# A change to a kernel

A Trainium2 kernel in Tile for eight cores. Each change is traced through the code before it is run; then its result is given, and at the end why.

## The inputs

From the reference program:

~~~python
D_MODEL = 1024
BATCH = 1
SEQ = 256
DEPTH = 2
N_A = DEPTH // 2
N_B = DEPTH - N_A
GLA_HEADS = 4
GLA_KD = D_MODEL // 2
GLA_VD = D_MODEL
GLA_DK = GLA_KD // GLA_HEADS
GLA_DV = GLA_VD // GLA_HEADS
GLA_RANK = 16
GLA_TAU = 16.0
GLA_CHUNK = 64
FOX_HEADS = 16
FOX_HEAD_DIM = 64
FOX_WIDTH = FOX_HEADS * FOX_HEAD_DIM
FOX_BLOCK = 128
D_FF = 2816
PLE_DIM = 256
LN_EPS = 1e-5
DEEPNORM_ALPHA = (2 * DEPTH) ** 0.25
DEEPNORM_BETA = (8 * DEPTH) ** -0.25
kernel_name = "yoco_gla_fox_macaron_deepnorm"
_drawn_inputs = setup_float32
def setup_float32(seed: int = 0) -> dict:
    key = jax.random.key(0)
    ks = jax.random.split(key, 32)
    f32 = jnp.float32
    def nrm(k, shape, fan_in, scale=1.0):
        return jax.random.normal(k, shape, f32) * (scale * fan_in ** -0.5)
    def gain(k, shape):
        return 1.0 + 0.02 * jax.random.normal(k, shape, f32)
    def bias(k, shape):
        return 0.02 * jax.random.normal(k, shape, f32)
    gla_in_width = 2 * GLA_KD + 2 * GLA_VD + GLA_RANK
    return {
        "x": jax.random.normal(ks[0], (BATCH, SEQ, D_MODEL), f32),
        "p": jax.random.normal(ks[1], (DEPTH, BATCH, SEQ, PLE_DIM), f32),
        "ffn1_w_in": nrm(ks[2], (DEPTH, D_MODEL, 2 * D_FF), D_MODEL),
        "ffn1_w_out": nrm(ks[3], (DEPTH, D_FF, D_MODEL), D_FF, DEEPNORM_BETA),
        "ln1_g": gain(ks[4], (DEPTH, D_MODEL)),
        "ln1_b": bias(ks[5], (DEPTH, D_MODEL)),
        "gla_w_in": nrm(ks[6], (N_A, D_MODEL, gla_in_width), D_MODEL),
        "gla_w_a2": nrm(ks[7], (N_A, GLA_RANK, GLA_KD), GLA_RANK),
        "gla_b_a": bias(ks[8], (N_A, GLA_KD)),
        "gla_gn_g": gain(ks[9], (N_A, GLA_VD)),
        "gla_gn_b": bias(ks[10], (N_A, GLA_VD)),
        "gla_w_o": nrm(ks[11], (N_A, GLA_VD, D_MODEL), GLA_VD, DEEPNORM_BETA),
        "fox_w_kvf": nrm(ks[12], (D_MODEL, 2 * FOX_WIDTH + FOX_HEADS), D_MODEL),
        "fox_b_f": 2.0 + 2.0 * jax.random.uniform(ks[13], (FOX_HEADS,), f32),
        "fox_w_in": nrm(ks[14], (N_B, D_MODEL, 2 * FOX_WIDTH), D_MODEL),
        "fox_w_o": nrm(ks[15], (N_B, FOX_WIDTH, D_MODEL), FOX_WIDTH, DEEPNORM_BETA),
        "ln2_g": gain(ks[16], (DEPTH, D_MODEL)),
        "ln2_b": bias(ks[17], (DEPTH, D_MODEL)),
        "ffn2_w_in": nrm(ks[18], (DEPTH, D_MODEL, 2 * D_FF), D_MODEL),
        "ffn2_w_out": nrm(ks[19], (DEPTH, D_FF, D_MODEL), D_FF, DEEPNORM_BETA),
        "ple_w_gate": nrm(ks[20], (DEPTH, D_MODEL, D_MODEL), D_MODEL),
        "ple_w_proj": nrm(ks[21], (DEPTH, PLE_DIM, D_MODEL), PLE_DIM, DEEPNORM_BETA),
        "ln3_g": gain(ks[22], (DEPTH, D_MODEL)),
        "ln3_b": bias(ks[23], (DEPTH, D_MODEL)),
    }
def setup_float32(seed=0):
    import zlib
    import numpy as np
    out = dict(_drawn_inputs(seed))
    spreads = {}
    factors = {'gla_w_a2': 2.913,
     'gla_b_a': 8.0,
     'gla_gn_g': 26.735,
     'gla_gn_b': 27.406,
     'fox_b_f': 30.576}
    for name, (base, spread) in spreads.items():
        noise = np.random.default_rng([zlib.crc32(name.encode()), seed]).standard_normal(out[name].shape)
        drawn = base * np.exp(spread * noise) if base else spread * noise
        out[name] = __import__('jax').numpy.asarray(drawn.astype(out[name].dtype))
    for name, factor in factors.items():
        out[name] = (out[name] * factor).astype(out[name].dtype)
    return out
def setup_inputs():
    return {k: jnp.asarray(v).astype(jnp.bfloat16) for k, v in setup_float32(0).items()}
~~~

## The kernel

This version passes the check below.

~~~python
import heapq
from concourse import mybir
import concourse.bass as bass
from concourse.masks import make_identity, make_lower_triangular, make_upper_triangular
G = [list(range(8))]
AF = mybir.ActivationFunctionType
OP = mybir.AluOpType
BF = mybir.dt.bfloat16
F32 = mybir.dt.float32
I32 = mybir.dt.int32
CORES = ("core_a", "core_b", "hbm")
ALPHA = 4.0 ** 0.25
EPS = 1e-5
NEG = -1.0e9
OFF = 5.5
SETL, SETS = "natural_log_exp_and_others", "silu_and_others"
def input_shard_spec():
    return {
        "ffn1_w_out": (None, CORES, None),
        "ffn2_w_out": (None, CORES, None),
        "gla_w_o": (None, CORES, None),
        "fox_w_o": (None, CORES, None),
        "gla_gn_g": (None, CORES),
        "gla_gn_b": (None, CORES),
        "ple_w_gate": (None, None, CORES),
        "ple_w_proj": (None, None, CORES),
    }
class Kernel:
    def __init__(self, tc, ins, outs):
        self.tc, self.nc, self.ins, self.out = tc, tc.nc, ins, outs[0]
    def load(self, eng, out, in_):
        ins = eng.dma_start(out=out, in_=in_)
        lst = self.loads
        if eng is self.nc.sync and self.window and len(lst) >= self.window:
            self.tc.add_manual_dep(
                ins.ins, lst[-self.window].ins.name,
                mybir.DependencyInfo(mybir.DependencyClass.Sync, mybir.DependencyReason.DATA),
                reason="load window")
        if eng is self.nc.sync:
            lst.append(ins)
        return ins
    def load_ffn(self, name, l, w, wo):
        nc, ins = self.nc, self.ins
        src = ins[name + "_w_in"][l].rearrange("(p k) n -> p k n", p=128)
        for k in range(0, 8, 2):
            self.load(nc.sync, w[:, k:k + 2, 0, 0:352], src[:, k:k + 2, bass.ds(self.pS * 352, 352)])
            self.load(nc.sync, w[:, k:k + 2, 1, 0:352], src[:, k:k + 2, bass.ds(self.pS * 352 + 2816, 352)])
        so = ins[name + "_w_out"][l]
        for b in range(2):
            self.load(nc.sync, wo[:, b, :], so[b * 128:(b + 1) * 128, :])
        self.load(nc.sync, wo[0:96, 2, :], so[256:352, :])
    def build(self):
        tc, nc, ins = self.tc, self.nc, self.ins
        self.loads, self.window = [], 8
        with tc.sbuf_pool(name="const", bufs=1) as cp, tc.sbuf_pool(name="work", bufs=2) as wp, \
                tc.psum_pool(name="psum", bufs=1) as pp:
            self.cp, self.wp, self.pp = cp, wp, pp
            T = lambda shape, dt, name: cp.tile(shape, dt, name=name)
            self.pS = nc.sync.partition_id()
            x_sb = [self.sb([128, 1024], BF, "part", h) for h in range(2)]
            for h in range(2):
                nc.scalar.dma_start(out=x_sb[h][:], in_=ins["x"][0, h * 128:(h + 1) * 128, :])
            self.ffw, self.ffo = {}, {}
            for key in ("10", "20", "11", "21"):
                self.ffw[key] = T([128, 8, 2, 352], BF, f"ffw{key}")
                self.ffo[key] = T([128, 3, 1024], BF, f"ffo{key}")
            self.load_ffn("ffn1", 0, self.ffw["10"], self.ffo["10"])
            self.lnp = T([128, 3, 2, 2, 8], BF, "lnp")
            for i in range(3):
                for j, s in enumerate("gb"):
                    nc.scalar.dma_start(out=self.lnp[:, i, j, :, :], in_=ins[f"ln{i+1}_{s}"].rearrange("l (p k) -> p l k", p=128))
            gw = ins["gla_w_in"][0].rearrange("(p k) n -> p k n", p=128)
            self.wa = T([128, 8, 16], BF, "wa")
            self.load(nc.sync, self.wa[:], gw[:, :, 3072:3088])
            self.wa2 = T([16, 128], BF, "wa2")
            self.ba = T([1, 128], BF, "ba")
            hS = self.pS // 2
            self.load(nc.sync, self.wa2[0:16, :], ins["gla_w_a2"][0][:, bass.ds(hS * 128, 128)])
            self.load(nc.sync, self.ba[:], ins["gla_b_a"][:, bass.ds(hS * 128, 128)])
            self.gn = T([128, 2], BF, "gn")
            self.load(nc.sync, self.gn[:, 0:1], ins["gla_gn_g"].rearrange("o p -> p o"))
            self.load(nc.sync, self.gn[:, 1:2], ins["gla_gn_b"].rearrange("o p -> p o"))
            self.window = 4
            self.gq = T([128, 8, 128], BF, "gq")
            self.gk = T([128, 8, 128], BF, "gk")
            self.gr = T([128, 8, 128], BF, "gr")
            self.gv = T([128, 8, 256], BF, "gv")
            self.load(nc.sync, self.gr[:], gw[:, :, bass.ds(self.pS * 128 + 2048, 128)])
            self.load(nc.sync, self.gq[:], gw[:, :, bass.ds(hS * 128, 128)])
            self.load(nc.sync, self.gk[:], gw[:, :, bass.ds(hS * 128 + 512, 128)])
            for k in range(0, 8, 4):
                self.load(nc.sync, self.gv[:, k:k + 4], gw[:, k:k + 4, bass.ds(hS * 256 + 1024, 256)])
            self.gwo = T([128, 1024], BF, "gwo")
            self.load(nc.sync, self.gwo[:], ins["gla_w_o"][0])
            self.wgate = T([128, 2, 1024], BF, "wgate")
            self.wproj = T([128, 2, 256], BF, "wproj")
            self.p_sb = T([128, 2, 2, 256], BF, "p_sb")
            self.load(nc.sync, self.p_sb[:].rearrange("t l h n -> t (l h) n"), ins["p"].rearrange("l o (h t) n -> t (l o h) n", t=128))
            self.load(nc.sync, self.wproj[:], ins["ple_w_proj"].rearrange("l (p k) n -> p l (k n)", p=128))
            self.load(nc.sync, self.wgate[:, 0], ins["ple_w_gate"][0].rearrange("(p k) n -> p (k n)", p=128))
            self.load_ffn("ffn2", 0, self.ffw["20"], self.ffo["20"])
            fk = ins["fox_w_kvf"].rearrange("(p k) n -> p k n", p=128)
            fi = ins["fox_w_in"][0].rearrange("(p k) n -> p k n", p=128)
            self.fk = T([128, 8, 128], BF, "fk")
            self.fv = T([128, 8, 130], BF, "fv")
            self.fq = T([128, 8, 128], BF, "fq")
            self.fg = T([128, 8, 128], BF, "fg")
            self.fwo = T([128, 1024], BF, "fwo")
            self.bfr = T([128, 2], BF, "bfr")
            self.load(nc.sync, self.fv[:, :, 128:130], fk[:, :, bass.ds(self.pS * 2 + 2048, 2)])
            self.load(nc.sync, self.fv[:, :, 0:128], fk[:, :, bass.ds(self.pS * 128 + 1024, 128)])
            self.load(nc.sync, self.fk[:], fk[:, :, bass.ds(self.pS * 128, 128)])
            self.load(nc.sync, self.bfr[:], ins["fox_b_f"][bass.ds(self.pS * 2, 2)].unsqueeze(0).to_broadcast([128, 2]))
            self.load_ffn("ffn1", 1, self.ffw["11"], self.ffo["11"])
            self.load(nc.sync, self.fq[:], fi[:, :, bass.ds(self.pS * 128, 128)])
            self.load(nc.sync, self.fg[:], fi[:, :, bass.ds(self.pS * 128 + 1024, 128)])
            self.load(nc.sync, self.fwo[:], ins["fox_w_o"][0])
            self.load(nc.sync, self.wgate[:, 1], ins["ple_w_gate"][1].rearrange("(p k) n -> p (k n)", p=128))
            self.load_ffn("ffn2", 1, self.ffw["21"], self.ffo["21"])
            self.pV = nc.vector.partition_id()
            self.pT = nc.tensor.partition_id()
            warm = T([128, 512], BF, "warm")
            nc.vector.memset(warm[:], 0.0)
            self.ident = T([128, 128], BF, "ident")
            make_identity(nc, self.ident[:])
            self.ident2 = T([128, 3, 128], BF, "ident2")
            identf = T([128, 128], F32, "identf")
            nc.vector.tensor_copy(identf[:], self.ident[:])
            hi = float(1.4140625)
            nc.vector.tensor_scalar(self.ident2[:, 0, :], identf[:], hi, None, op0=OP.mult)
            nc.vector.tensor_scalar(self.ident2[:, 1, :], identf[:], ALPHA - hi, None, op0=OP.mult)
            nc.vector.tensor_scalar(self.ident2[:, 2, :], identf[:], 0.5, None, op0=OP.mult)
            self.own = T([128, 2, 128], BF, "own")
            nc.vector.memset(self.own[:], 0.0)
            nc.vector.tensor_copy(self.own[:, bass.ds(self.pV // 4, 1), :], self.ident2[:, 2:3, :])
            self.sel = T([128, 16], BF, "sel")
            self.selw = T([128, 4, 16], F32, "selw")
            iv = identf[:].rearrange("p (j t) -> p j t", t=16)
            nc.vector.tensor_tensor(self.selw[:], iv[:, 0:4, :], iv[:, 4:8, :], op=OP.add)
            nc.vector.tensor_tensor(self.selw[:, 0:2, :], self.selw[:, 0:2, :], self.selw[:, 2:4, :], op=OP.add)
            nc.vector.tensor_tensor(self.sel[:], self.selw[:, 0, :], self.selw[:, 1, :], op=OP.add)
            self.ones = T([128, 128], BF, "ones")
            nc.vector.memset(self.ones[:], 1.0 / 1024.0)
            self.one = T([1, 128], BF, "one")
            nc.vector.memset(self.one[:], 1.0)
            self.eps = T([128, 1], F32, "eps")
            nc.vector.memset(self.eps[:], EPS)
            self.zeros = T([128, 64], BF, "zeros")
            nc.vector.memset(self.zeros[:], 0.0)
            self.tri = T([128, 256], BF, "tri")
            nc.gpsimd.memset(self.tri[:], 1.0)
            nc.gpsimd.affine_select(out=self.tri[:, 0:128], in_=self.tri[:, 0:128], compare_op=OP.is_ge, fill=0.0,
                                    base=0, pattern=[[1, 128]], channel_multiplier=-1)
            self.neg = T([128, 128], BF, "neg")
            nc.gpsimd.memset(self.neg[:], 0.0)
            nc.gpsimd.affine_select(out=self.neg[:], in_=self.neg[:], compare_op=OP.is_ge, fill=NEG,
                                    base=0, pattern=[[-1, 128]], channel_multiplier=1)
            self.rmask = T([128, 128], F32, "rmask")
            nc.gpsimd.memset(self.rmask[:], 1.0)
            nc.gpsimd.memset(self.rmask[:, 0:1], 0.0)
            nc.gpsimd.memset(self.rmask[:, 64:65], 0.0)
            self.jV = (self.pV % 2) * 128
            self.lnf = T([128, 3, 2, 2, 8], F32, "lnf")
            nc.vector.tensor_scalar(self.lnf[:, :, 0], self.lnp[:, :, 0], 0.375, None, op0=OP.mult)
            nc.vector.tensor_copy(self.lnf[:, :, 1], self.lnp[:, :, 1])
            self.gnf = T([128, 2], F32, "gnf")
            self.bff = T([128, 2], F32, "bff")
            self.a2a = [[T([128, 1024], BF, f"a2a{s}_{h}") for h in range(2)] for s in range(6)]
            self.ag = [[T([128, 8, 128], BF, f"ag{s}_{h}") for h in range(2)] for s in range(6)]
            shared = [t[:] for s in range(6) for h in range(2) for t in (self.a2a[s][h], self.ag[s][h])]
            self.kT = T([128, 256], BF, "kT")
            self.vS = [T([128, 128], BF, f"vS{h}") for h in range(2)]
            self.nl = T([128, 2, 2, 2], BF, "nl")
            self.fl = T([128, 2, 2], F32, "fl")
            self.gstate = T([128, 256], BF, "gstate")
            self.wz = T([128, 8, 128], BF, "wz")
            self.stage = [0, 0]
            E = mybir.EngineType
            with tc.collective(replica_groups=G, shared_outs=shared, sems=24) as cc:
                self.cc = cc
                with tc.manual_schedule(engines={E.PE, E.Activation, E.DVE, E.Pool}):
                    nc.scalar.preload_act_table_set(SETS)
                    wps = self.ps([128, 512], F32, "warmp", "T")
                    for i in range(7):
                        nc.tensor.matmul(wps[:], warm[:, 0:128], warm[:], start=True, stop=True)
                    self.x0 = []
                    self.xown = [None, None]
                    for h in range(2):
                        x0 = T([128, 8, 128], BF, f"x0T{h}")
                        for k4 in range(2):
                            ps = self.ps([128, 4, 128], BF, "xtp", f"{'XZ'[k4]}{h}")
                            for k in range(4):
                                nc.tensor.transpose(ps[:, k, :], x_sb[h][:, k4 * 4 + k::8], self.ident[:])
                            if k4 == 0:
                                nc.vector.tensor_copy(x0[:, 0:4, :], ps[:])
                            else:
                                nc.scalar.copy(x0[:, 4:8, :], ps[:])
                        xo = T([128, 16, 8], BF, f"xown{h}")
                        nc.vector.tensor_copy(xo[:].rearrange("p t k -> p k t"), x0[:, :, bass.ds(self.pV * 16, 16)])
                        self.x0.append(x0)
                        self.xown[h] = xo
                    self.xs = [(lambda k, h=h: self.x0[h][:, k, :]) for h in range(2)]
                    self.merge([self.half(0), self.half(1), self.prep()], [0.0, OFF + 1.9, 6.0])
    def merge(self, gens, starts):
        q = [(s, i) for i, s in enumerate(starts)]
        heapq.heapify(q)
        while q:
            t, i = heapq.heappop(q)
            try:
                dt = next(gens[i])
                heapq.heappush(q, (t + dt, i))
            except StopIteration:
                pass
    def prep(self):
        nc = self.nc
        nc.gpsimd.tensor_copy(self.gnf[:], self.gn[:])
        nc.gpsimd.tensor_copy(self.bff[:], self.bfr[:])
        tp = self.ps([16, 8, 128], BF, "wtp", "T")
        for k in range(8):
            nc.tensor.transpose(tp[:, k, :], self.wa[:, k, :], self.ident[:])
        waT = self.sb([16, 8, 128], BF, "waT", 0)
        nc.vector.tensor_copy(waT[:], tp[:])
        yield 0.8
        for z in range(2):
            wp = self.ps([128, 4, 128], F32, "wzp", "T")
            for k in range(4):
                nc.tensor.matmul(wp[:, k, :], waT[:, z * 4 + k, :], self.wa2[0:16, :], start=True, stop=True)
            nc.scalar.copy(self.wz[:, z * 4:z * 4 + 4, :], wp[:])
            yield 0.8
    def half(self, h):
        yield from self.ffn(h, "10", first=True)
        if h == 1:
            self.nc.scalar.preload_act_table_set(SETL)
        yield from self.reduce_ln(h, 0, 0, 0)
        yield from self.gla(h)
        if h == 1:
            self.nc.scalar.preload_act_table_set(SETS)
        yield from self.reduce_ln(h, 1, 1, 0)
        yield from self.ffn(h, "20", ple=0)
        yield from self.reduce_ln(h, 2, 2, 0)
        yield from self.ffn(h, "11", kvf=True)
        yield from self.reduce_ln(h, 3, 0, 1)
        yield from self.fox(h)
        if h == 1:
            self.nc.scalar.preload_act_table_set(SETS)
        yield from self.reduce_ln(h, 4, 1, 1)
        yield from self.ffn(h, "21", ple=1)
        yield from self.reduce_ln(h, 5, 2, 1)
        yield from self.store(h)
    def ps(self, shape, dt, name, tag):
        return self.pp.tile(shape, dt, name=name, tag=tag, bufs=1)
    def sb(self, shape, dt, name, h):
        return self.wp.tile(shape, dt, name=name, tag=name + f"_{h}", bufs=1)
    def ffn(self, h, key, ple=None, first=False, kvf=False):
        nc = self.nc
        w, wo, xs = self.ffw[key], self.ffo[key], self.xs[h]
        sil, hT = [None] * 3, [None] * 3
        M = (128, 128, 96)
        sil = [self.sb([128, 128], F32, f"sil{b}", h) for b in range(3)]
        hT = [self.sb([128, 128], BF, f"hT{b}", h) for b in range(3)]
        def up(ps, j, b, k, start, stop):
            c = slice(b * 128, b * 128 + M[b])
            nc.tensor.matmul(ps[0:M[b], j, :], w[:, k, 0, c], xs(k), start=start, stop=False)
            nc.tensor.matmul(ps[0:M[b], j + 1, :], w[:, k, 1, c], xs(k), start=False, stop=stop)
        def act(ps, j, b):
            m = M[b]
            nc.scalar.activation(sil[b][0:m], ps[0:m, j, :], AF.Silu)
            nc.vector.scalar_tensor_tensor(hT[b][0:m], sil[b][0:m], 0.5, ps[0:m, j + 1, :], op0=OP.mult, op1=OP.mult)
        if first and h == 0:
            X = self.ps([128, 4, 128], F32, "ffx", f"X{h}")
            Z = self.ps([128, 2, 128], F32, "ffz", f"Z{h}")
            for k in range(8):
                up(Z, 0, 1, k, k == 0, k == 7)
                for b in ((0, 2) if k < 7 else (2, 0)):
                    up(X, b, b, k, k + b == 0, k == 7 and b == 0)
                if k % 2:
                    yield 1.0
            act(Z, 0, 1)
            act(X, 0, 0)
            yield 0.6
            act(X, 2, 2)
            order = (1, 0, 2)
        else:
            for b in range(3):
                ps = self.ps([128, 2, 128], F32, "ffx", f"{'XZX'[b]}{h}")
                for k in range(8):
                    up(ps, 0, b, k, k == 0, k == 7)
                act(ps, 0, b)
                yield 0.9
            order = (0, 1, 2)
        if ple is not None:
            pl = self.ple(h, ple)
            yield 0.3
        if kvf:
            self.kvf_f(h)
        Y = [self.ps([128, 512], F32, f"Y{n}", f"Y{n}") for n in range(2)]
        for i, b in enumerate(order):
            if i == 2 and ple is not None:
                for n in range(2):
                    nc.tensor.matmul(Y[n][:, bass.ds((self.pT % 4) * 128, 128)], self.own[:, n, :], pl[:], start=False, stop=False)
            for n in range(2):
                nc.tensor.matmul(Y[n][:], hT[b][0:M[b]], wo[0:M[b], b, n * 512:(n + 1) * 512], start=(i == 0), stop=(i == 2))
            yield 0.45
        if kvf and h == 1:
            nc.scalar.preload_act_table_set(SETL)
        yield from self.evac_send(h, Y)
        if kvf:
            self.kvf(h)
    def ple(self, h, l):
        nc = self.nc
        xs = self.xs[h]
        pT = self.sb([128, 2, 128], BF, "pT", h)
        tp = self.ps([128, 2, 128], BF, "ptp", "T")
        for kb in range(2):
            nc.tensor.transpose(tp[:, kb, :], self.p_sb[:, l, h, kb::2], self.ident[:])
        nc.vector.tensor_copy(pT[:], tp[:])
        zp = self.ps([128, 2, 128], F32, "zp", "T")
        for k in range(8):
            nc.tensor.matmul(zp[:, 0, :], xs(k), self.wgate[:, l, k * 128:(k + 1) * 128], start=(k == 0), stop=(k == 7))
        for kb in range(2):
            nc.tensor.matmul(zp[:, 1, :], pT[:, kb, :], self.wproj[:, l, kb * 128:(kb + 1) * 128], start=(kb == 0), stop=(kb == 1))
        th = self.sb([128, 128], F32, "plth", h)
        nc.scalar.activation(th[:], zp[:, 0, :], AF.Tanh, scale=0.5)
        pl = self.sb([128, 128], BF, "pl", h)
        nc.vector.scalar_tensor_tensor(pl[:], th[:], 1.0, zp[:, 1, :], op0=OP.add, op1=OP.mult)
        return pl
    def evac_send(self, h, Y):
        nc, cc = self.nc, self.cc
        s = self.stage[h]
        part = self.sb([128, 1024], BF, f"part", h)
        nc.vector.tensor_copy(part[:, 0:512], Y[0][:])
        nc.scalar.copy(part[:, 512:1024], Y[1][:])
        sem = cc.sems[(s * 2 + h) * 2]
        recv = self.a2a[s][h]
        n = cc.remote_dma_broadcast_einops(recv[:], part[:], remote_sem=sem, rearrange="R (S t) f -> S (R t) f")
        cc.wait_inc(sem, n, acquire=[recv[:]])
        yield 0.6
    def reduce_ln(self, h, s, i, l):
        nc, cc = self.nc, self.cc
        recv = self.a2a[s][h]
        S = self.ps([128, 160], F32, "lnS", "S")
        xo = self.xown[h][:].rearrange("p t k -> p (t k)")
        nc.tensor.matmul(S[:, 0:128], self.ident2[:, 0, :], xo, start=True, stop=False)
        nc.tensor.matmul(S[:, 0:128], self.ident2[:, 1, :], xo, start=False, stop=False)
        yield 1.4
        for k in range(8):
            nc.tensor.matmul(S[:, k:128:8], recv[:, k::8], self.sel[:], start=False, stop=(k == 7))
        yield 0.3
        rr = self.sb([128, 2, 128], BF, "rr", h)
        nc.vector.tensor_copy(rr[:, 0, :], S[:, 0:128])
        nc.vector.tensor_tensor(rr[:, 1, :], S[:, 0:128], rr[:, 0, :], op=OP.mult)
        yield 0.5
        st = S[:, 128:160].rearrange("p (a t) -> p a t", a=2)
        for k in range(8):
            nc.tensor.matmul(st, self.ones[:], rr[:, :, k::8], start=(k == 0), stop=(k == 7))
        yield 0.4
        bc = lambda a: a.unsqueeze(2).to_broadcast([128, 16, 8])
        bk = lambda a: a.unsqueeze(1).to_broadcast([128, 16, 8])
        q = self.sb([128, 6, 16], F32, "lnq", h)
        t0, v, y0, t, w, p = (q[:, j, :] for j in range(6))
        y = self.sb([128, 16], F32, "lny", h)
        d = self.sb([128, 16, 8], F32, "lnd", h)
        dg = self.sb([128, 16, 8], F32, "lndg", h)
        mu = self.sb([128, 16], F32, "lnmu", h)
        nc.vector.tensor_copy(mu[:], st[:, 0])
        nc.vector.tensor_tensor(t0, mu[:], mu[:], op=OP.mult)
        nc.vector.scalar_tensor_tensor(v, st[:, 1], EPS, t0, op0=OP.add, op1=OP.subtract)
        nc.vector.tensor_tensor(d[:], S[:, 0:128].rearrange("p (t k) -> p t k", k=8), bc(mu[:]), op=OP.subtract)
        yield 0.5
        nc.vector.tensor_scalar(y0.bitcast(I32), v.bitcast(I32), -0.5, 1597463007.0, op0=OP.mult, op1=OP.add)
        nc.vector.tensor_tensor(t, y0, y0, op=OP.mult)
        nc.vector.tensor_tensor(dg[:], d[:], bk(self.lnf[:, i, 0, l, :]), op=OP.mult)
        nc.vector.tensor_tensor(w, t, v, op=OP.mult)
        yield 0.6
        nc.vector.scalar_tensor_tensor(p, w, -10.0 / 3.0, w, op0=OP.add, op1=OP.mult)
        nc.vector.scalar_tensor_tensor(y[:], p, 5.0, y0, op0=OP.add, op1=OP.mult)
        yield 0.4
        nc.vector.tensor_tensor(d[:], dg[:], bc(y[:]), op=OP.mult)
        xn = self.cp.tile([128, 16, 8], BF, name=f"xn{s}_{h}")
        nc.vector.tensor_tensor(xn[:], d[:], bk(self.lnf[:, i, 1, l, :]), op=OP.add)
        self.xown[h] = xn
        sem = cc.sems[(s * 2 + h) * 2 + 1]
        ev = self.ag[s][h]
        n = cc.remote_dma_broadcast_einops(ev[:], xn[:].rearrange("p t k -> p (t k)"), remote_sem=sem, repeat="R p f -> S p R f")
        cc.wait_inc(sem, n, acquire=[ev[:]])
        evf = ev[:].rearrange("p r f -> p (r f)")
        self.xs[h] = lambda k: evf[:, k::8]
        self.stage[h] = s + 1
        yield 0.6 + 1.4
    def softplus_na(self, src, shape, h, name):
        nc = self.nc
        a = self.sb(shape, F32, name + "a", h)
        nc.scalar.activation(a[:], src, AF.Abs)
        nc.scalar.activation(a[:], a[:], AF.Exp, scale=-1.0)
        nc.scalar.activation(a[:], a[:], AF.Ln, bias=1.0)
        return a
    def gla(self, h):
        nc, xs = self.nc, self.xs[h]
        X, Z, TT = f"X{h}", f"Z{h}", "T"
        zr = self.ps([128, 2, 128], F32, "zr", X)
        nc.tensor.matmul(zr[:, 0, :], self.ba[:], self.one[:], start=True, stop=False)
        for k in range(8):
            nc.tensor.matmul(zr[:, 0, :], self.wz[:, k, :], xs(k), start=False, stop=False)
        for k in range(8):
            nc.tensor.matmul(zr[:, 1, :], self.gr[:, k, :], xs(k), start=False, stop=(k == 7))
        yield 0.95
        la = self.sb([128, 2, 128], F32, "la", h)
        a = self.softplus_na(zr[:], [128, 2, 128], h, "gl")
        qkv = self.ps([128, 4, 128], F32, "gqk", Z)
        qk, vp = qkv[:, 0:2, :], qkv[:, 2:4, :].rearrange("p a b -> p (a b)")
        for k in range(8):
            nc.tensor.matmul(qk[:, 0, :], self.gq[:, k, :], xs(k), start=(k == 0), stop=False)
        for k in range(8):
            nc.tensor.matmul(qk[:, 1, :], self.gk[:, k, :], xs(k), start=False, stop=(k == 7))
        yield 0.9
        for k in range(8):
            nc.tensor.matmul(vp, xs(k), self.gv[:, k, :], start=(k == 0), stop=(k == 7))
        nc.vector.scalar_tensor_tensor(la[:], zr[:], 0.0, a[:], op0=OP.min, op1=OP.subtract)
        yield 0.4
        c = self.sb([128, 128], F32, "gc", h)
        nc.vector.tensor_tensor_scan(c[:], self.rmask[:], la[:, 0, :], 0.0, op0=OP.mult, op1=OP.add)
        sg = self.sb([128, 128], F32, "gsg", h)
        nc.scalar.activation(sg[:], la[:, 1, :], AF.Exp)
        yield 0.4
        E = [self.sb([128, 128], F32, f"gE{j}", h) for j in range(3)]
        l16 = self.sb([128, 2], F32, "gl16", h)
        nc.vector.tensor_scalar(l16[:], c[:, 63::64], 1.0 / 16, None, op0=OP.mult)
        v = self.sb([128, 256], BF, "gv", h)
        nc.vector.tensor_copy(v[:], vp)
        nc.scalar.activation(E[0][:], c[:], AF.Exp, scale=1.0 / 16)
        nc.scalar.activation(E[1][:], c[:], AF.Exp, scale=-1.0 / 16)
        yield 0.45
        nchunk = 2 if h == 0 else 1
        for j in range(nchunk):
            nc.scalar.activation(E[2][:, j * 64:(j + 1) * 64], c[:, j * 64:(j + 1) * 64], AF.Exp, bias=l16[:, j:j + 1], scale=-1.0 / 16)
        qd = self.sb([128, 128], BF, "gqd", h)
        ki = self.sb([128, 128], BF, "gki", h)
        ks = self.sb([128, 128], BF, "gks", h)
        nc.vector.scalar_tensor_tensor(qd[:], qk[:, 0, :], 128.0 ** -0.5, E[0][:], op0=OP.mult, op1=OP.mult)
        nc.vector.tensor_tensor(ki[:], qk[:, 1, :], E[1][:], op=OP.mult)
        yield 0.4
        W = 64 * nchunk
        nc.vector.tensor_tensor(ks[:, 0:W], qk[:, 1, 0:W], E[2][:, 0:W], op=OP.mult)
        sr = self.sb([128, 2, 128], F32, "gsr", h)
        nc.vector.tensor_tensor(sr[:, 0, :], zr[:, 1, :], sg[:], op=OP.mult)
        at = self.ps([128, 128], F32, "gat", TT)
        nc.tensor.matmul(at[64:128, 0:64], self.zeros[:], qd[:, 0:64], start=True, stop=True)
        nc.tensor.matmul(at[0:64, 0:64], ki[:, 0:64], qd[:, 0:64], start=True, stop=True)
        nc.tensor.matmul(at[64:128, 64:128], ki[:, 64:128], qd[:, 64:128], start=True, stop=True)
        nc.tensor.matmul(at[0:64, 64:128], ks[:, 0:64], qd[:, 64:128], start=True, stop=True)
        yield 0.35
        aT = self.sb([128, 128], BF, "gaT", h)
        nc.vector.tensor_tensor(aT[:], at[:], self.tri[:, 0:128], op=OP.mult)
        if h == 1:
            q3 = self.sb([128, 64], BF, "gq3", h)
            nc.vector.tensor_scalar(q3[:], qd[:, 64:128], E[0][:, 63:64], None, op0=OP.mult)
        nc.vector.tensor_scalar(sr[:, 1, :], sr[:, 0, :], self.gnf[:, 1:2], None, op0=OP.mult)
        nc.vector.tensor_scalar(sr[:, 0, :], sr[:, 0, :], self.gnf[:, 0:1], None, op0=OP.mult)
        yield 0.3
        o = self.ps([128, 256], F32, "go", X)
        nc.tensor.matmul(o[:], aT[:], v[:], start=True, stop=(h == 0))
        if h == 1:
            nc.tensor.matmul(o[0:64, :], qd[:, 0:64], self.gstate[:], start=False, stop=True)
            nc.tensor.matmul(o[64:128, :], q3[:], self.gstate[:], start=False, stop=True)
        yield 0.35
        bs = self.sb([128, 6], F32, "gbs", h)
        nc.vector.bn_stats(bs[:], o[:])
        mv = self.sb([128, 2], F32, "gmv", h)
        nc.vector.bn_aggr(mv[:], bs[:])
        yield 0.6
        y = self.sb([128, 1], F32, "gny", h)
        nc.scalar.activation(y[:], mv[:, 1:2], AF.Ln, bias=self.eps[:])
        nc.scalar.activation(y[:], y[:], AF.Exp, scale=-0.5)
        yield 0.6
        on = self.sb([128, 128], BF, "gon", h)
        nc.vector.tensor_scalar(on[:], o[:, bass.ds(self.jV, 128)], mv[:, 0:1], y[:], op0=OP.subtract, op1=OP.mult)
        yield 0.3
        tp = self.ps([128, 128], BF, "gtp", TT)
        nc.tensor.transpose(tp[:], on[:], self.ident[:])
        yield 0.2
        t1 = self.sb([128, 128], F32, "gt1", h)
        nc.vector.tensor_tensor(t1[:], tp[:], sr[:, 0, :], op=OP.mult)
        og = self.sb([128, 128], BF, "gog", h)
        nc.vector.tensor_tensor(og[:], t1[:], sr[:, 1, :], op=OP.add)
        yield 0.55
        Y = [self.ps([128, 512], F32, f"Y{n}", f"Y{n}") for n in range(2)]
        for n in range(2):
            nc.tensor.matmul(Y[n][:], og[:], self.gwo[:, n * 512:(n + 1) * 512], start=True, stop=True)
        yield 0.45
        yield from self.evac_send(h, Y)
        if h == 0:
            kst = self.sb([128, 128], BF, "gkst", h)
            nc.vector.tensor_scalar(kst[:, 0:64], ks[:, 0:64], E[0][:, 127:128], None, op0=OP.mult)
            nc.vector.tensor_copy(kst[:, 64:128], ks[:, 64:128])
            tk = self.ps([128, 128], BF, "gtk", TT)
            nc.tensor.transpose(tk[:], kst[:], self.ident[:])
            kT = self.sb([128, 128], BF, "gkT", h)
            nc.vector.tensor_copy(kT[:], tk[:])
            gs = self.ps([128, 256], F32, "gs", Z)
            nc.tensor.matmul(gs[:], kT[:], v[:], start=True, stop=True)
            nc.vector.tensor_copy(self.gstate[:], gs[:])
    def kvf_f(self, h):
        nc, xs = self.nc, self.xs[h]
        fp = self.ps([128, 2], F32, "ffp", "T")
        for k in range(8):
            nc.tensor.matmul(fp[:], xs(k), self.fv[:, k, 128:130], start=(k == 0), stop=(k == 7))
        nc.vector.tensor_tensor(self.fl[:, h, :], fp[:], self.bff[:], op=OP.add)
    def kvf(self, h):
        nc, xs = self.nc, self.xs[h]
        if h == 1:
            a = self.softplus_na(self.fl[:], [128, 2, 2], h, "fl_")
            lf = self.sb([128, 2, 2], F32, "lf", h)
            nc.vector.scalar_tensor_tensor(lf[:], self.fl[:], 0.0, a[:], op0=OP.min, op1=OP.subtract)
            nc.vector.tensor_scalar(self.nl[:, :, :, 0], lf[:], -1.0, None, op0=OP.mult)
            nc.vector.scalar_tensor_tensor(self.nl[:, :, :, 1], lf[:], -1.0, self.nl[:, :, :, 0], op0=OP.mult, op1=OP.subtract)
        kv = self.ps([128, 256], F32, "fkv", f"Z{h}")
        for k in range(8):
            nc.tensor.matmul(kv[:, 128:256], xs(k), self.fv[:, k, 0:128], start=(k == 0), stop=False)
        for k in range(8):
            nc.tensor.matmul(kv[:, 0:128], self.fk[:, k, :], xs(k), start=False, stop=(k == 7))
        nc.scalar.copy(self.vS[h][:], kv[:, 128:256])
        nc.scalar.copy(self.kT[:, h * 128:(h + 1) * 128], kv[:, 0:128])
    def fox(self, h):
        nc, xs = self.nc, self.xs[h]
        nk = 128 * (h + 1)
        nl = self.nl
        qg = self.ps([128, 2, 128], F32, "fqg", "T")
        for k in range(8):
            nc.tensor.matmul(qg[:, 0, :], self.fq[:, k, :], xs(k), start=(k == 0), stop=(k == 7))
        qT = self.sb([128, 128], BF, "fqT", h)
        nc.vector.tensor_scalar(qT[:], qg[:, 0, :], 0.125, None, op0=OP.mult)
        Ls = [self.ps([128, 256], F32, f"fL{e}", f"{'XZ'[e]}{h}") for e in range(2)]
        kw = dict(start=False, stop=False)
        for e in range(2):
            L = Ls[e]
            nc.tensor.matmul(L[:, 0:nk], nl[:, 0, e, 0:1].to_broadcast([128, 128]), self.tri[:, 0:nk], start=True, stop=False)
            nc.tensor.matmul(L[:, 0:nk], nl[:, 0, e, 1:2].to_broadcast([128, 128]), self.tri[:, 0:nk], **kw)
            if h == 1:
                for z in range(2):
                    nc.tensor.matmul(L[:, 128:256], nl[:, 1, e, z:z + 1].to_broadcast([128, 128]), self.tri[:, 0:128], **kw)
            nc.tensor.matmul(L[:, nk - 128:nk], self.ident[:], self.neg[:], **kw)
        for e in range(2):
            nc.tensor.matmul(Ls[e][:, 0:nk], qT[e * 64:(e + 1) * 64, :], self.kT[e * 64:(e + 1) * 64, 0:nk], start=False, stop=True)
        yield 1.3
        for k in range(8):
            nc.tensor.matmul(qg[:, 1, :], self.fg[:, k, :], xs(k), start=(k == 0), stop=(k == 7))
        nm = self.sb([128, 2], F32, "fnm", h)
        for e in range(2):
            nc.vector.tensor_reduce(nm[:, e:e + 1], Ls[e][:, 0:nk], axis=mybir.AxisListType.X, op=OP.max, negate=True)
        yield 0.4
        P = [self.sb([128, 256], BF, f"fP{e}", h) for e in range(2)]
        rs = [self.sb([128, 1], F32, f"frs{e}", h) for e in range(2)]
        rc = [self.sb([128, 1], F32, f"frc{e}", h) for e in range(2)]
        Pn = [self.sb([128, 256], BF, f"fPn{e}", h) for e in range(2)]
        for e in range(2):
            nc.scalar.activation(P[e][:, 0:nk], Ls[e][:, 0:nk], AF.Exp, bias=nm[:, e:e + 1], accum_out=rs[e][:])
        yield 0.6
        for e in range(2):
            nc.vector.reciprocal(rc[e][:], rs[e][:])
            nc.vector.tensor_scalar(Pn[e][:, 0:nk], P[e][:, 0:nk], rc[e][:], None, op0=OP.mult)
        yield 0.4
        nb = nk // 128
        tp = self.ps([128, 2, nb, 128], BF, "ftp", f"X{h}")
        PT = self.sb([128, 2, nb, 128], BF, "fPT", h)
        for e in range(2):
            for b in range(nb):
                nc.tensor.transpose(tp[:, e, b, :], Pn[e][:, b * 128:(b + 1) * 128], self.ident[:])
        nc.vector.tensor_copy(PT[:], tp[:])
        a = self.softplus_na(qg[:, 1, :], [128, 128], h, "fg_")
        lg = self.sb([128, 128], F32, "flg", h)
        nc.vector.scalar_tensor_tensor(lg[:], qg[:, 1, :], 0.0, a[:], op0=OP.min, op1=OP.subtract)
        sg = self.sb([128, 128], F32, "fsg", h)
        nc.scalar.activation(sg[:], lg[:], AF.Exp)
        yield 0.6
        oT = self.ps([128, 128], F32, "foT", f"Z{h}")
        for e in range(2):
            for b in range(nb):
                nc.tensor.matmul(oT[e * 64:(e + 1) * 64, :], self.vS[b][:, e * 64:(e + 1) * 64], PT[:, e, b, :], start=(b == 0), stop=(b == nb - 1))
        yield 0.3
        og = self.sb([128, 128], BF, "fog", h)
        nc.vector.tensor_tensor(og[:], sg[:], oT[:], op=OP.mult)
        yield 0.35
        Y = [self.ps([128, 512], F32, f"Y{n}", f"Y{n}") for n in range(2)]
        for n in range(2):
            nc.tensor.matmul(Y[n][:], og[:], self.fwo[:, n * 512:(n + 1) * 512], start=True, stop=True)
        yield 0.45
        yield from self.evac_send(h, Y)
    def store(self, h):
        nc, xs = self.nc, self.xs[h]
        o = self.sb([128, 128, 8], BF, "part", h)
        for z in range(2):
            ps = self.ps([128, 4, 128], BF, "stp", f"{'XZ'[z]}{h}")
            for k in range(4):
                nc.tensor.transpose(ps[:, k, :], xs(z * 4 + k), self.ident[:])
            dst = o[:, :, z * 4:z * 4 + 4].rearrange("t p k -> t k p")
            if z == 0:
                nc.vector.tensor_copy(dst, ps[:])
            else:
                nc.scalar.copy(dst, ps[:])
        nc.sync.dma_start(out=self.out[0, h * 128:(h + 1) * 128, :], in_=o[:].rearrange("t p k -> t (p k)"))
        yield 1.0
def kernel(tc, ins, outs):
    Kernel(tc, ins, outs).build()
~~~

## The check

Each version is built for the chip and then run in the instruction-level simulator with its race detector on. The run must end, and the outputs must be finite and agree with the reference within bounds. A version can fail by a data race, a semaphore race, a deadlock, NaN or inf, wrong values, a read of memory that it has not written, or a refusal by the build. The simulator fills memory that was never written with NaN and refuses most reads of bytes that still belong to an earlier tile. Tile gives a tile its slot at its first write; tiles of one tag take their slots in the order in which the code first writes them, while other ready work may be reordered; a deadlock over slots is found when the kernel is built.

## Change 1, to the kernel above

~~~diff
--- before.py
+++ after.py
@@ -58,17 +58,18 @@
             T = lambda shape, dt, name: cp.tile(shape, dt, name=name)
             self.pS = nc.sync.partition_id()
             x_sb = [self.sb([128, 1024], BF, "part", h) for h in range(2)]
-            for h in range(2):
-                nc.scalar.dma_start(out=x_sb[h][:], in_=ins["x"][0, h * 128:(h + 1) * 128, :])
+            self.x_sb = x_sb
+            nc.scalar.dma_start(out=x_sb[0][:], in_=ins["x"][0, 0:128, :])
             self.ffw, self.ffo = {}, {}
             for key in ("10", "20", "11", "21"):
                 self.ffw[key] = T([128, 8, 2, 352], BF, f"ffw{key}")
                 self.ffo[key] = T([128, 3, 1024], BF, f"ffo{key}")
             self.load_ffn("ffn1", 0, self.ffw["10"], self.ffo["10"])
+            nc.scalar.dma_start(out=x_sb[1][:], in_=ins["x"][0, 128:256, :])
             self.lnp = T([128, 3, 2, 2, 8], BF, "lnp")
             for i in range(3):
-                for j, s in enumerate("gb"):
-                    nc.scalar.dma_start(out=self.lnp[:, i, j, :, :], in_=ins[f"ln{i+1}_{s}"].rearrange("l (p k) -> p l k", p=128))
+                for j, c in enumerate("gb"):
+                    self.load(nc.sync, self.lnp[:, i, j, :, :], ins[f"ln{i+1}_{c}"].rearrange("l (p k) -> p l k", p=128))
             gw = ins["gla_w_in"][0].rearrange("(p k) n -> p k n", p=128)
             self.wa = T([128, 8, 16], BF, "wa")
             self.load(nc.sync, self.wa[:], gw[:, :, 3072:3088])
@@ -117,6 +118,10 @@
             self.load(nc.sync, self.fwo[:], ins["fox_w_o"][0])
             self.load(nc.sync, self.wgate[:, 1], ins["ple_w_gate"][1].rearrange("(p k) n -> p (k n)", p=128))
             self.load_ffn("ffn2", 1, self.ffw["21"], self.ffo["21"])
+            E = mybir.EngineType
+            ORD = {E.PE, E.Activation, E.DVE, E.Pool}
+            man = tc.manual_schedule(engines=ORD)
+            man.__enter__()
             self.pV = nc.vector.partition_id()
             self.pT = nc.tensor.partition_id()
             warm = T([128, 512], BF, "warm")
@@ -161,8 +166,6 @@
             nc.gpsimd.memset(self.rmask[:, 64:65], 0.0)
             self.jV = (self.pV % 2) * 128
             self.lnf = T([128, 3, 2, 2, 8], F32, "lnf")
-            nc.vector.tensor_scalar(self.lnf[:, :, 0], self.lnp[:, :, 0], 0.375, None, op0=OP.mult)
-            nc.vector.tensor_copy(self.lnf[:, :, 1], self.lnp[:, :, 1])
             self.gnf = T([128, 2], F32, "gnf")
             self.bff = T([128, 2], F32, "bff")
             self.a2a = [[T([128, 1024], BF, f"a2a{s}_{h}") for h in range(2)] for s in range(6)]
@@ -175,32 +178,16 @@
             self.gstate = T([128, 256], BF, "gstate")
             self.wz = T([128, 8, 128], BF, "wz")
             self.stage = [0, 0]
-            E = mybir.EngineType
+            man.__exit__(None, None, None)
             with tc.collective(replica_groups=G, shared_outs=shared, sems=24) as cc:
                 self.cc = cc
-                with tc.manual_schedule(engines={E.PE, E.Activation, E.DVE, E.Pool}):
+                with tc.manual_schedule(engines=ORD):
                     nc.scalar.preload_act_table_set(SETS)
                     wps = self.ps([128, 512], F32, "warmp", "T")
-                    for i in range(7):
+                    for i in range(4):
                         nc.tensor.matmul(wps[:], warm[:, 0:128], warm[:], start=True, stop=True)
-                    self.x0 = []
-                    self.xown = [None, None]
-                    for h in range(2):
-                        x0 = T([128, 8, 128], BF, f"x0T{h}")
-                        for k4 in range(2):
-                            ps = self.ps([128, 4, 128], BF, "xtp", f"{'XZ'[k4]}{h}")
-                            for k in range(4):
-                                nc.tensor.transpose(ps[:, k, :], x_sb[h][:, k4 * 4 + k::8], self.ident[:])
-                            if k4 == 0:
-                                nc.vector.tensor_copy(x0[:, 0:4, :], ps[:])
-                            else:
-                                nc.scalar.copy(x0[:, 4:8, :], ps[:])
-                        xo = T([128, 16, 8], BF, f"xown{h}")
-                        nc.vector.tensor_copy(xo[:].rearrange("p t k -> p k t"), x0[:, :, bass.ds(self.pV * 16, 16)])
-                        self.x0.append(x0)
-                        self.xown[h] = xo
-                    self.xs = [(lambda k, h=h: self.x0[h][:, k, :]) for h in range(2)]
-                    self.merge([self.half(0), self.half(1), self.prep()], [0.0, OFF + 1.9, 6.0])
+                    self.x0, self.xown, self.xs = [None, None], [None, None], [None, None]
+                    self.merge([self.half(0), self.half(1), self.prep()], [0.0, OFF + 1.9, 6.5])
     def merge(self, gens, starts):
         q = [(s, i) for i, s in enumerate(starts)]
         heapq.heapify(q)
@@ -213,13 +200,14 @@
                 pass
     def prep(self):
         nc = self.nc
-        nc.gpsimd.tensor_copy(self.gnf[:], self.gn[:])
-        nc.gpsimd.tensor_copy(self.bff[:], self.bfr[:])
+        nc.vector.tensor_scalar(self.lnf[:, :, 0], self.lnp[:, :, 0], 0.375, None, op0=OP.mult)
+        nc.vector.tensor_copy(self.lnf[:, :, 1], self.lnp[:, :, 1])
         tp = self.ps([16, 8, 128], BF, "wtp", "T")
         for k in range(8):
             nc.tensor.transpose(tp[:, k, :], self.wa[:, k, :], self.ident[:])
         waT = self.sb([16, 8, 128], BF, "waT", 0)
         nc.vector.tensor_copy(waT[:], tp[:])
+        nc.vector.tensor_copy(self.gnf[:], self.gn[:])
         yield 0.8
         for z in range(2):
             wp = self.ps([128, 4, 128], F32, "wzp", "T")
@@ -228,6 +216,22 @@
             nc.scalar.copy(self.wz[:, z * 4:z * 4 + 4, :], wp[:])
             yield 0.8
     def half(self, h):
+        nc, T = self.nc, lambda shape, dt, name: self.cp.tile(shape, dt, name=name)
+        x0 = T([128, 8, 128], BF, f"x0T{h}")
+        self.x0[h] = x0
+        for k4 in range(2):
+            ps = self.ps([128, 4, 128], BF, "xtp", f"{'XZ'[k4]}{h}")
+            for k in range(4):
+                nc.tensor.transpose(ps[:, k, :], self.x_sb[h][:, k4 * 4 + k::8], self.ident[:])
+            if k4 == 0:
+                nc.vector.tensor_copy(x0[:, 0:4, :], ps[:])
+            else:
+                nc.scalar.copy(x0[:, 4:8, :], ps[:])
+        self.xs[h] = lambda k: x0[:, k, :]
+        yield 0.5
+        xo = T([128, 16, 8], BF, f"xown{h}")
+        nc.vector.tensor_copy(xo[:].rearrange("p t k -> p k t"), x0[:, :, bass.ds(self.pV * 16, 16)])
+        self.xown[h] = xo
         yield from self.ffn(h, "10", first=True)
         if h == 1:
             self.nc.scalar.preload_act_table_set(SETL)
@@ -492,7 +496,7 @@
             kst = self.sb([128, 128], BF, "gkst", h)
             nc.vector.tensor_scalar(kst[:, 0:64], ks[:, 0:64], E[0][:, 127:128], None, op0=OP.mult)
             nc.vector.tensor_copy(kst[:, 64:128], ks[:, 64:128])
-            tk = self.ps([128, 128], BF, "gtk", TT)
+            tk = self.ps([128, 128], BF, "gtk", Z)
             nc.tensor.transpose(tk[:], kst[:], self.ident[:])
             kT = self.sb([128, 128], BF, "gkT", h)
             nc.vector.tensor_copy(kT[:], tk[:])
@@ -501,6 +505,8 @@
             nc.vector.tensor_copy(self.gstate[:], gs[:])
     def kvf_f(self, h):
         nc, xs = self.nc, self.xs[h]
+        if h == 0:
+            nc.vector.tensor_copy(self.bff[:], self.bfr[:])
         fp = self.ps([128, 2], F32, "ffp", "T")
         for k in range(8):
             nc.tensor.matmul(fp[:], xs(k), self.fv[:, k, 128:130], start=(k == 0), stop=(k == 7))
~~~

### Trace

1. Hunks in order.
 - Loads: `x_sb[0]` is still loaded first on the scalar queue. `x_sb[1]` (tag `part_1`) now follows the traced `load_ffn`. The six `lnp` loads move to `self.load(nc.sync, ...)`.
 - `man = tc.manual_schedule(engines=ORD)` now encloses the constant setup.
 - The two `lnf` operations leave the setup.
 - `man.__exit__` comes before `tc.collective`. Warm matmuls drop from 7 to 4, the x0 loop goes away, and prep starts at 6.5.
 - `prep`: `lnf` and `gnf` are written on the vector engine; `bff` leaves.
 - `half`: builds x0 (PSUM tags `X{h}`, `Z{h}`), yields 0.5, then builds xown.
 - `gtk` goes from tag T to `Z{h}`.
 - `kvf_f`: `bff` is written when h is 0.

2. Loads. The six `lnp` loads are appended to `self.loads` under `self.window` 8, so each waits for the load eight places earlier. Every such edge points backwards in trace order, and every target is a `cp` tile with bufs=1 that nothing recycles, so no load waits on compute. A cycle would need a load behind a compute instruction; none is printed. The source pattern and destination are those of the old scalar loads, with no cast, which the Trainium skill allows on the SP queue. The loop variable `c` is not used later in `build`.

3. `x_sb[1]`. Does its slot order hold? Tag `part_1` is first written by this DMA, then by `evac_send(1)`, then by `store(1)`. The transposes that read `self.x_sb[1]` stand in `half(1)` before its ffn, so the first tile is released before the next write. `self.x_sb` is set before any use, and `part_0` runs the same way.

4. Setup under fixed order. Could the four queues lock each other? The vector engine needs `ident` at `nc.vector.tensor_copy(identf[:], self.ident[:])`; `make_identity` is traced before it. The later Pool operations, on `tri`, `neg` and `rmask`, take no vector result. The vector chain through `ident2`, `own`, `selw` and `sel` is written in dependency order. PE and ACT have no compute here beyond `partition_id`. The body of `make_identity` is not printed, but it is traced as one run ahead of its reader. `man.__exit__(None, None, None)` closes the block before the second one opens, so the two do not nest.

5. Moved name `lnf`: is it written before its first read in trace order? The merge times decide. half(0): x0 at 0.0; at 0.5 xown and k=0,1; k pairs again at 1.5, 2.5, 3.5; `act(Z)` and `act(X,0)` at 4.5; Y with i=0 at 5.1, i=1 at 5.55, i=2 at 6.0; `evac_send` at 6.45; `reduce_ln` at 7.05. prep runs at 6.5, 7.3 and 8.1. The first `lnf` read is `dg`, in the segment at 7.05+1.4+0.3+0.5+0.4+0.5 = 10.15. The write at 6.5 comes 3.65 earlier.

6. Other moved names. `wz` is written at 7.3 and 8.1, and read by `gla(0)` at 7.05+6.1 = 13.15. `gnf` is written at 6.5 and first read inside gla. `bff` is written in `kvf_f(0)` right before the add that reads it; `kvf_f(1)` runs 5.5 later. `bfr` comes from a sync load that waits on no compute, so the vector queue can stall there but not for ever.

7. x0, xs, xown. `self.xs[h] = lambda k: x0[:, k, :]` captures a local of each generator, so the halves do not mix. `ffn` fetches `self.xs[h]` only after the assignment. xown is written in the segment that starts the ffn, long before `reduce_ln` reads it. All eight k blocks are written: 0:4 by vector, 4:8 by scalar.

8. PSUM tags at the start. In half(0), `xtp` on X0 and Z0 is read by two copies in the same segment, then `ffx` X0 and `ffz` Z0 start with their own start flags. half(1) at 7.4 uses X1 and Z1 only. Tag T goes warmp, wtp, wzp, wzp, each finished within its segment. Eight tags (X0, Z0, X1, Z1, T, S, Y0, Y1) still make eight banks.

9. Does the added 0.5 change how the halves interleave? With fixed order, a shared tag first written by one half while the other half's release lies later on the vector queue, behind an instruction that needs that write, would deadlock. Each half gains 0.5 internally and prep starts 0.5 later, so relative times stay as before apart from the new x0 segments. Checked directly: half(0) reduce 7.05, gla 13.15, reduce 20.95, ffn20 27.05, reduce 32.0, ffn11 38.1, reduce 42.75, fox 48.85, reduce 53.85, ffn21 59.95. half(1): ffn10 7.9, reduce 12.55, gla 18.65, reduce 26.45, ffn20 32.55, reduce 37.5, ffn11 43.6, reduce 48.25, fox 54.35, reduce 59.35.
 - Tag S is held about 2.6 from the start of each reduce: 7.05, 12.55, 20.95, 26.45, 32.0, 37.5, 42.75, 48.25, 53.85, 59.35. No two windows meet.
 - Tag T: `gtp` of half 0 is written at 19.15 and read at 19.35; `gat` of half 1 is written at 22.15. `fqg` of half 0 holds 48.85 to 51.55, after `ffp` of half 1 at 46.3 and before half 1's `fqg` at 54.35, which ends at 57.05, before half 0's ple at 62.65.
 - Tags Y: half 0 gla at 19.9, half 1 gla at 25.4, half 0 ffn20 at 30.05. They stay apart.
 Rounding in the sums cannot move these gaps.

10. `gtk` on Z0. Its previous tenant `gqk` is read last by `ks`, traced well before the tail of `gla(0)`. Then: transpose into `gtk`, vector copy to `kT`, `gs` on Z0 from `kT`. The `gs` write needs `gtk` released, and the copy that releases it is also what feeds the matmul, so the chain is straight. `gs` opens with `start=True`, which by the Trainium skill's page on PSUM clears the bank's bits on its quadrants and overwrites. The bf16 transpose has 128 unit-step columns, even and word aligned, as the same page requires. `gstate` is written at 20.95 and first read by half 1 at 22.8.

11. Table sets. `SETL` is preloaded at 12.55 by half 1, ahead of half 0's gla at 13.15; `SETS` at 26.45, ahead of ffn20 at 27.05; `SETL` at 47.65, ahead of fox at 48.85. The new first segment uses only a scalar copy, which the ScalarE page lists as filler in every set.

12. Operands. The vector `gnf`, `bff` and `lnf` casts are SBUF to SBUF with a single source. No new tile appears, so space does not grow.

13. Weighing. No step leaves a fault. The riskiest new access is the read of `lnf` in `reduce_ln`, closed by the prep start of 6.5 against 10.15; next is `gtk` on Z0, closed by the `kT` copy. What stays open is builder behaviour for the manually entered schedule. The forecast is that this version passes.

Verdict before the run: it passes the check (chance of passing: 88 in 100).

### Result

The version passed the check.

## Why change 1 passed

A near version deadlocked:

~~~text
concourse.bass_interp.DeadlockException: Deadlock detected!
Tile gtk_779 (needed by I-780, InstMatmult from kernel.py::500) is waiting for a slot of tag 'T' of pool 'psum' (bufs=1); all of that tag's slots are held by gat_771.
If the tiles on a line above must be live at the same time, raise bufs= for their tag or give some of them another tag.
Core 0, ins I-782, InstTensorCopy from kernel.py::502 deadlocked waiting for instruction I-780, InstMatmult from kernel.py::500 to complete in instruction I-782
Core 0, ins I-784, InstMatmult from kernel.py::504 deadlocked waiting for instruction I-782, InstTensorCopy from kernel.py::502 to complete in instruction I-784
[cut]
~~~

From that version to this one:

~~~diff
--- before.py
+++ after.py
@@ -188,5 +188,5 @@
                         nc.tensor.matmul(wps[:], warm[:, 0:128], warm[:], start=True, stop=True)
                     self.x0, self.xown, self.xs = [None, None], [None, None], [None, None]
-                    self.merge([self.half(0), self.half(1), self.prep()], [0.0, OFF + 0.5, 6.5])
+                    self.merge([self.half(0), self.half(1), self.prep()], [0.0, OFF + 1.9, 6.5])
     def merge(self, gens, starts):
         q = [(s, i) for i, s in enumerate(starts)]
@@ -497,5 +497,5 @@
             nc.vector.tensor_scalar(kst[:, 0:64], ks[:, 0:64], E[0][:, 127:128], None, op0=OP.mult)
             nc.vector.tensor_copy(kst[:, 64:128], ks[:, 64:128])
-            tk = self.ps([128, 128], BF, "gtk", TT)
+            tk = self.ps([128, 128], BF, "gtk", Z)
             nc.tensor.transpose(tk[:], kst[:], self.ident[:])
             kT = self.sb([128, 128], BF, "gkT", h)
~~~

In the near version half 1 started at `OFF + 0.5` = 6.0 and `gtk` sat on tag T. Half 1's `gla` then began at 17.25, so its `gat` was written at 20.75 and read by the `aT` multiply only at 21.10. The tail of `gla(0)` falls at 20.95, between the two.

The message matches: `gtk_779`, needed by I-780, waits for T, held by `gat_771`. That `gat` is half 1's, since half 0's was followed by `gtp` on T. I-782, the `kT` copy, waits for I-780, and I-784, the `gs` matmul, waits for I-782. The releasing `aT` multiply stands behind the `kT` copy in the fixed vector order, which closes the cycle.

This version breaks the cycle with `"gtk", Z` and with `OFF + 1.9`, which puts `gat` at 22.15 and its read at 22.5. By that arithmetic either edit alone separates them; not run. On `Z0` the previous tile, `gqk`, is last read by `ks` in the segment at 16.65.

The slot half of the rule shows in the message: with bufs=1, `gtk` waits for as long as `gat` holds the slot of tag T. That `manual_schedule` keeps each engine's traced order is not printed; it is inferred from the deadlock, since an `aT` multiply allowed to run ahead of the `kT` copy would have freed the slot. The near version gives no program for a chip.

The trace in hindsight. The forecast was right. Step 9 decided it by recomputing the segment times, with step 10 closing the `gtk` move. Recounted: `gla(0)` tail 20.95, half 1's `gat` 22.15, its read 22.5, `gstate` read 22.8, first `lnf` read 10.15, all as written.

Step 9 lists ten of the twelve S windows. The other two, at 64.9 and 70.4, also meet nothing. Step 13 ranked the `lnf` read first, whereas the near run shows that the T slot around `gtk` was the tighter place. Step 4 rested on the unprinted body of `make_identity`, and the entry of the schedule by hand was left open; the pass settles both for the simulator.

To carry over. When the start offset of one interleaved generator changes, or a tile in a single-slot PSUM tag moves, recompute on fixed engine orders whether another generator first writes that tag between the tag's write and its last read.
